# A change to a kernel

A Trainium2 kernel in raw Bass. Each change is traced through the code before it is run; then its result is given, and at the end why.

## The inputs

From the reference program:

~~~python
D_MODEL = 1024
BATCH = 1
SEQ = 1024
DEPTH = 1
DEC_BATCH = 8
DEC_SEQ = 16
PAST_LEN = 512
CHUNK = 64
Q_BLOCK = 128
MIX_DIM = D_MODEL
SSD_WIDTH = MIX_DIM // 2
SSD_HEADDIM = 64
SSD_HEADS = SSD_WIDTH // SSD_HEADDIM
SSD_GROUPS = 2
SSD_HPG = SSD_HEADS // SSD_GROUPS
SSD_STATE = 128
SSD_CONV = 4
SSD_CHUNK = CHUNK
SSD_CONV_DIM = SSD_WIDTH + 2 * SSD_GROUPS * SSD_STATE
DA_WIDTH = MIX_DIM - SSD_WIDTH
DA_DK = 64
DA_DV = 2 * DA_DK
DA_HEADS = DA_WIDTH // DA_DV
REL_BUCKETS = 32
REL_MAX_DIST = 128
D_FF = ((8 * D_MODEL // 3 + 127) // 128) * 128
FFN_CONV = 3
EPS = 1e-6
IN_DIM = SSD_WIDTH + SSD_CONV_DIM + SSD_HEADS + 3 * DA_WIDTH
SPLITS = [SSD_WIDTH,
          SSD_WIDTH + SSD_CONV_DIM,
          SSD_WIDTH + SSD_CONV_DIM + SSD_HEADS,
          SSD_WIDTH + SSD_CONV_DIM + SSD_HEADS + DA_WIDTH,
          SSD_WIDTH + SSD_CONV_DIM + SSD_HEADS + 2 * DA_WIDTH]
kernel_name = 'hybrid_ssd_diffattn_streaming_encoder_step'
~~~

The reference program's inputs, by name, type and shape:

~~~text
x_prompt: float32 [1, 1024, 1024]
x_sample: float32 [8, 16, 1024]
c_prompt: float32 [1, 1024]
c_sample: float32 [8, 1024]
cache_k: float32 [1, 8, 512, 4, 128]
cache_v: float32 [1, 8, 512, 4, 128]
state_ssm: float32 [1, 8, 8, 64, 128]
state_ssm_conv: float32 [1, 8, 3, 1024]
state_ffn_conv: float32 [1, 8, 2, 5632]
w_ada: float32 [1, 1024, 6144]
b_ada: float32 [1, 6144]
norm_mix_w: float32 [1, 1024]
w_in: float32 [1, 1024, 3080]
ssm_conv_w: float32 [1, 4, 1024]
ssm_conv_b: float32 [1, 1024]
ssm_dt_bias: float32 [1, 8]
ssm_a_log: float32 [1, 8]
ssm_d: float32 [1, 8]
ssm_norm_w: float32 [1, 512]
lambda_q1: float32 [1, 64]
lambda_k1: float32 [1, 64]
lambda_q2: float32 [1, 64]
lambda_k2: float32 [1, 64]
attn_subln_w: float32 [1, 128]
rel_bias: float32 [32, 4]
w_out: float32 [1, 1024, 1024]
norm_ffn_w: float32 [1, 1024]
w_up: float32 [1, 1024, 5632]
ffn_conv_w: float32 [1, 3, 5632]
ffn_conv_b: float32 [1, 5632]
w_down: float32 [1, 2816, 1024]
final_norm_w: float32 [1024]
~~~

## The kernel

This version passes the check below. Parts that the changes do not touch are left out, as marked.

~~~python
from contextlib import ExitStack
import numpy as np
import concourse.bass as bass
from concourse import mybir
F32 = mybir.dt.float32
F32R = mybir.dt.float32r
ALU = mybir.AluOpType
ACT = mybir.ActivationFunctionType
AX = mybir.AxisListType
P = 128
D = 1024
KT = D // P
SEQ, NB, TS, PAST = 1024, 8, 16, 512
T = SEQ + NB * TS
NT = T // P
NPT = SEQ // P
HS, HP, HN = 8, 64, 128
# ... lines 18 to 28 left out
def constants():
# ... lines 30 to 37 left out
    c["upto_p"], c["after_p"] = le, gt
    c["upto_s"], c["after_s"] = le & same, gt & same
# ... lines 40 to 57 left out
    at, cols = 0, {}
# ... lines 59 to 62 left out
def build(nc, a, o):
# ... lines 64 to 74 left out
    cursor = [base]
    def at(name, shape, off, dt=F32):
        n = int(np.prod(shape[1:])) * 4
        assert off + n <= top, (name, off + n - top)
        return nc.alloc_sbuf_tensor_at(name, shape, dt, offset=off)
    def keep(name, shape, dt=F32):
        off = cursor[0]
        cursor[0] = off + (int(np.prod(shape[1:])) * 4 + 31) // 32 * 32
        return at(name, shape, off, dt)
    class Region:
        def __init__(self, off, end):
            self.off, self.end = off, end
        def __call__(self, name, shape, dt=F32):
            off = self.off
            self.off = off + (int(np.prod(shape[1:])) * 4 + 31) // 32 * 32
            assert self.off <= self.end, (name, self.off - self.end)
            return at(name, shape, off, dt)
    CONST = keep("CONST", [P, NCONST])
    def C(name, rows=P, c0=0, c1=None):
        lo, hi = ccols[name]
        return CONST[0:rows, lo + c0:(hi if c1 is None else lo + c1)]
    WR = keep("weights_raw", [P, 3, D])
    wh0_off = cursor[0]
    WH = [keep(f"weights_hi{i}", [P, D], F32R) for i in range(3)]
    WL = [keep(f"weights_lo{i}", [P, D], F32R) for i in range(3)]
    XSQ = [at(f"x_squares_unread{i}", [P, D], cursor[0] - (i + 1) * D * 4) for i in range(2)]
    xr_off = cursor[0]
    XR = keep("x_rows", [P, 2, D])
# ... lines 103 to 110 stand in the diff
    LAM = keep("lambda_terms", [P, 4])
    MX = keep("row_max", [P, 8])
    LS = keep("row_sum", [P, 8])
    RL = keep("row_factor", [P, 8])
    SSY = keep("y_squares", [P, 2 * NT])
    HB = keep("head_vectors", [P, 4, HS])
    DT = keep("dt", [P, NT, HS])
# ... lines 118 to 123 stand in the diff
    EL = at("eps_of_rows", [P, NH * NPT + 1], sm_off + 4 * NH * NPT)
    ESM = keep("decays", [P, 176])
    KEEP_END = cursor[0]
    R1 = cursor[0]
    R2 = R1 + 2 * KT * T * 4
    R3 = R2 + KT * T * 4
    R4 = R3 + 4 * T * 4
    r = Region(xr_off, xr_off + 8192)
    CROW = r("cond_rows", [NCOND, D])
    CROWS = r("cond_silu", [NCOND, D])
    r = Region(R4, R4 + 2 * (XB_W + T) * 4)
    VROW = r("vector_rows", [21, P])
    BROW = r("b_ada_rows", [48, P])
    SROW = r("ssm_conv_rows", [29, D])
# ... lines 138 to 145 left out
    WA = [at(f"w_ada{i}", [P, KT, 512], R1 + off) for i, off in enumerate((2 * HALF, 0, HALF, 3 * HALF))]
    XIN = at("x_T", [P, NT, KT, P], R2)
    XBC = at("xbc_T", [P, 8, T], R2)
    ZT = at("z_T", [P, 4, T], R3)
    r = Region(R3, R4)
    UA = [r(f"w_ada_unit{i}", [P, D]) for i in range(4)]
    MRL = r("mod_rows_late", [P, 512])
    GR = at("gate_rows", [NCOND, 2, D], xr_off)
    r = Region(R4, top)
    XRAW = r("conv_in", [P, 2, XB_W])
    CACC = r("conv_acc", [P, 2, T])
    WDT = r("w_dt", [P, KT, HS])
    WDTH = r("w_dt_hi", [P, KT, HS], F32R)
    WDTL = r("w_dt_lo", [P, KT, HS], F32R)
    DTROW = r("dt_by_heads", [HS, T])
    CT = r("cond_T", [P, KT, 32])
# ... lines 162 to 167 stand in the diff
    XDE2 = [r("ssd_xdt_end_a", [P, 512]), second("ssd_xdt_end_b", [P, 512])]
    YX2 = [r("ssd_y_a", [P, 512]), second("ssd_y_b", [P, 512])]
    BC2 = [r("ssd_b_cb_a", [P, 4, P]), second("ssd_b_cb_b", [P, 4, P])]
    Y2 = r("ssd_y2", [P, 512])
# ... lines 172 to 177 stand in the diff
    H0 = [XBC[:, pr, 0:SEQ] for pr in range(4)]
    r = Region(R2, R3)
    QT = r("q_T", [P, NH, T])
    KTT = r("k_T", [P, NH, T])
    r = Region(R4, top)
    VTOK = r("v_rows", [P, NT, 512])
    tmpa_off = r.off
    TMPA = r("kv_tmp_a", [P, T])
    BIASP = at("bias_prompt", [P, NH, 256], wh0_off)
    TMPB = at("kv_tmp_b", [P, T], xr_off)
    brev_off = tmpa_off + 4096 + 576
    BREV3 = at("bias_flipped_a", [P, 3, 256], brev_off)
    BIASS = at("bias_sample", [P, 144], brev_off)
    BREV1 = at("bias_flipped_b", [P, 256], xr_off + 4608)
# ... lines 192 to 235 left out
    ff = r.off
# ... lines 237 to 243 left out
    assert r.off >= ff + 4 * (NA + 2) * 4 + 32
    SQJ = at("squares_unread", [P, D], r.off)
# ... lines 246 to 266 left out
    with ctx:
        PS = ctx.enter_context(nc.psum_tensor("PS", [P, 8, 512], F32))
        sems = {}
        def sem(name):
            if name not in sems:
                sems[name] = ctx.enter_context(nc.semaphore(name))
            return sems[name]
# ... lines 274 to 278 left out
        def mark(ins, name):
            count[name] = count.get(name, 0) + 1
            ins.then_inc(sem(name), 1)
        ONCE = {
            "pe_once": ["cond_turned", "setup_turned", "dt_raw", "dt_turned", "tails_turned", "sums", "state_turned", "yo_rows", "bias_turned", "bias_s_turned", "ffn_turned"],
            "dve_once": ["cond_T", "bias_vec", "dt_by_heads", "dt_n", "dta", "sums_out", "tail_rows", "state_rows", "bias_ready", "bias_s"],
            "act_once": ["cond_silu", "dt_ln", "decays", "ssy_sd"],
        }
        def once(name):
            of = next(k for k, v in ONCE.items() if name in v)
            return sem(of), ONCE[of].index(name) + 1
# ... lines 290 to 357 left out
        x_all = [a["x_prompt"][0, j * P:(j + 1) * P, :] for j in range(NPT)] + \
# ... lines 359 to 390 left out
        PROMPT_AT = [WORK.index(("p", t)) for t in range(NH * NPT)]
# ... lines 392 to 439 left out
        def _(sp):
# ... lines 441 to 458 left out
            setup(HB[:, 0, :], a["ssm_dt_bias"].to_broadcast([P, HS]))
            setup(HB[:, 1, :], a["ssm_a_log"].to_broadcast([P, HS]))
            setup(HB[:, 2, :], a["ssm_d"].to_broadcast([P, HS]))
            for i, n in enumerate(("lambda_q1", "lambda_k1", "lambda_q2", "lambda_k2")):
                setup(LQK[:, i, :], a[n].to_broadcast([P, DK]))
# ... lines 464 to 513 left out
        def _(pe):
            ident = C("ident")
            def turn(out, src, rows=P):
                return pe.transpose(out, src, C("ident", rows, 0, rows))
            pe.wait_ge(sem("cond_in"), 48)
            pe.wait_ge(*once("cond_silu"))
# ... lines 520 to 538 left out
            def ada_sum(c):
                pe.wait_ge(sem("ada_row"), c + 1)
                for k in range(4):
                    mm = pe.matmul(PS[:, ADA_BANKS[c], k * NCOND:(k + 1) * NCOND], MR[:, c % 2, k * P:(k + 1) * P],
                                   C("cond_sum"), start=True, stop=True)
                mm.then_inc(sem("ada_summed"), 1)
            def ada_products(c):
# ... lines 546 to 548 left out
                if c == 3:
                    pe.wait_ge(sem("xT_dve"), NT)
                    pe.wait_ge(sem("xT_act"), NT)
# ... lines 552 to 558 left out
            pe.wait_ge(*once("cond_T"))
# ... lines 560 to 594 left out
            def late_sum(s):
# ... lines 596 to 599 left out
                if s < 2:
                    for half in range(2):
                        mm = pe.matmul(PS[0:NCOND, 4 + half, :], C(f"cond_sum{half}"), MRL[:, :], start=True, stop=True)
                else:
                    for k in range(KT):
                        mm = pe.matmul(PS[:, 6, k * NCOND:(k + 1) * NCOND], MRL[:, (k % 4) * P:(k % 4 + 1) * P],
                                       C(f"cond_sum{k // 4}"), start=True, stop=True)
# ... lines 607 to 613 left out
            def first_units(g, half):
                if (g, half) == (0, 0):
                    weights_ready(pe, 0)
                if (g, half) == (1, 0):
                    pe.wait_ge(sem("xT_dve"), NT)
                    pe.wait_ge(sem("xT_act"), NT)
                if (g, half) == (2, 0):
                    pe.wait_ge(sem("ada_sum_out"), 2)
                cols = slice(g * TG, (g + 1) * TG)
                for k in HALVES[half]:
# ... lines 624 to 627 left out
                    for n in range(2):
# ... lines 629 to 631 left out
                        ws = slice(k * P, (k + 1) * P)
# ... lines 633 to 667 left out
            for g in range(NG):
                mm = products(PS[0:HS, 4 + g, 0:TG],
# ... lines 670 to 673 left out
            pe.wait_ge(*once("dt_by_heads"))
            for j in range(NT):
                mm = turn(PS[:, 7, j * HS:(j + 1) * HS], DTROW[:, j * P:(j + 1) * P], HS)
# ... lines 677 to 682 left out
            pe.wait_ge(*once("dta"))
            for j in range(NT):
                up, af = (C("upto_p"), C("after_p")) if j < NPT else (C("upto_s"), C("after_s"))
                pe.matmul(PS[:, 7, j * 16:j * 16 + 8], up, DTA[:, j, :], start=True, stop=True)
                pe.matmul(PS[:, 7, j * 16 + 8:j * 16 + 16], af, DTA[:, j, :], start=True, stop=True)
            for pr in range(4):
                mm = pe.matmul(PS[:, 7, 144 + pr * NB:144 + (pr + 1) * NB], XD2[0][:, pr * P:(pr + 1) * P],
                               C("inblk"), start=True, stop=True)
            mm.then_inc(sem("pe_once"), 1)
            in_unit(11)
            def ssd_in(j):
                cols = slice(j * P, (j + 1) * P)
# ... lines 695 to 698 left out
                else:
                    pe.wait_ge(sem("proj_out"), 36)
                    pe.wait_ge(sem("xbc_silu"), 8)
                    pe.wait_ge(*once("tail_rows"))
                    pe.wait_ge(*once("sums_out"))
                for k in range(4):
                    turn(PS[:, 0, k * P:(k + 1) * P], XBC[:, k, cols])
                for k in range(4):
                    turn(PS[:, 1, k * P:(k + 1) * P], ZT[:, k, cols])
                for g in range(2):
                    turn(PS[:, 2, g * P:(g + 1) * P], XBC[:, 4 + g, cols])
                for g in range(2):
                    mm = pe.matmul(PS[:, 2, (2 + g) * P:(3 + g) * P], XBC[:, 4 + g, cols], XBC[:, 6 + g, cols],
                                   start=True, stop=True)
                mm.then_inc(sem("ssd_in"), 1)
# ... lines 714 to 722 stand in the diff
                XD, XDE, BC = XD2[j % 2], XDE2[j % 2], BC2[j % 2]
                pe.wait_ge(sem("ssd_m"), j + 1)
                if j >= 1:
                    pe.wait_ge(sem("ssd_state"), j)
                for h in range(HS):
                    mm = pe.matmul(PS[:, 5, h * HP:(h + 1) * HP], SEG[:, j % 2, h, :], XD[:, h * HP:(h + 1) * HP],
                                   start=True, stop=True)
                if 1 <= j < NPT:
                    for g in range(2):
                        mm = pe.matmul(PS[:, 6, g * 256:(g + 1) * 256], XBC[:, 6 + g, cols],
                                       HT[:, g * 256:(g + 1) * 256], start=True, stop=True)
                if j < NPT:
                    pe.wait_ge(sem("xde"), j + 1)
# ... lines 736 to 738 left out
                mm.then_inc(sem("ssd_out"), 1)
            ssd_in(0)
            for j in range(NPT):
                ssd_in(j + 1)
                ssd_out(j)
            pe.wait_ge(sem("ssd_state"), NPT)
            pe.wait_ge(sem("ssd_read"), NT)
# ... lines 746 to 748 left out
            def h0_turn(pr):
                pe.wait_ge(sem(f"h0_in{pr}"), 16)
                if pr == 0:
                    pe.wait_ge(*once("state_rows"))
                    pe.wait_ge(sem("z_rows"), NT)
# ... lines 754 to 759 left out
            for pr in range(4):
# ... lines 761 to 770 left out
                if pr == 0:
                    pe.wait_ge(sem("xde"), NT)
                    pe.wait_ge(sem("seg_exp"), NT)
                else:
                    pe.wait_ge(sem("h_new"), pr)
                for half in range(2):
                    mm = pe.matmul(PS[:, 3 + half, :], XDE2[0][:, pr * P:(pr + 1) * P],
                                   SEG[:, 1, 4 * half:4 * half + 4, :], start=True, stop=True)
                mm.then_inc(sem("h_add"), 1)
            ssd_out(NPT)
# ... lines 781 to 786 left out
            pe.wait_ge(sem("bc_rows"), NT)
            pe.wait_ge(sem("h_new"), 4)
            def kv_turn(i):
# ... lines 790 to 793 left out
                for j in range(NT):
# ... lines 795 to 803 left out
            def bias_turns():
                pe.wait_ge(sem("bias_in"), 16 * (2 + 2 * NH))
                pe.wait_ge(sem("y_cols"), NT)
                for h in range(NH):
                    mm = pe.matmul(PS[:, 3 + 4 * (h // 2), (h % 2) * 256:(h % 2 + 1) * 256], C("flip"),
                                   BREV3[:, h, :] if h < 3 else BREV1[:, :], start=True, stop=True)
                mm.then_inc(sem("pe_once"), 1)
            def bias_s_turn():
                pe.wait_ge(*once("bias_ready"))
                pe.matmul(PS[:, 3, 0:144], C("flip16"), BREVS[:, :], start=True, stop=True)\
# ... lines 814 to 830 left out
            def scores(w):
                h, i = PROMPT[WORK[w][1]]
                if w == 0:
                    pe.wait_ge(sem("proj_out"), 72)
                    pe.wait_ge(*once("bias_s"))
# ... lines 836 to 899 left out
            def attn_values_s(w):
# ... lines 901 to 905 left out
                for k in range(5):
                    for h in range(NH):
                        rhs = VC[:, k, h * P:(h + 1) * P] if k < 4 else VTOK[:, NPT, h * P:(h + 1) * P]
# ... lines 909 to 931 left out
            def o_sum(i):
# ... lines 933 to 935 left out
                pe.matmul(PS[:, 6 + i % 2, 0:TG], C("ones"), SQ[:, i % 4, :], start=True, stop=False)
                g, h = divmod(i, NH)
                for q in range(3):
                    j = 3 * g + q
                    row = h * NPT + TILE_ORDER.index(j) if j < NPT else NH * NPT
                    mm = pe.matmul(PS[:, 6 + i % 2, q * P:(q + 1) * P], EL[:, row:row + 1].to_broadcast([P, P]), ident,
                                   start=False, stop=q == 2)
                mm.then_inc(sem("o_sum"), 1)
            for g in range(3):
                for f in range(KT):
# ... lines 946 to 954 left out
                    for jj in range(3):
                        for half in range(2):
                            if f == 0 and g >= 1:
                                pe.wait_ge(sem("mix_out"), 6 * (g - 1) + 2 * jj + half + 1)
                            lhs = slice((3 * g + jj) * P, (3 * g + jj + 1) * P)
                            ws = slice(half * 512, (half + 1) * 512)
# ... lines 961 to 1004 left out
            for s, (kind, grp, i) in enumerate(MIXED):
                n = N_MIXED + s
                weights_ready(pe, n)
                if kind == "u":
                    if i == 0:
                        pe.wait_ge(sem("h_lo"), NT)
# ... lines 1011 to 1019 left out
                for jj in range(3):
                    for half in range(2):
                        if f == 0 and gg >= 1:
                            pe.wait_ge(sem("down_out"), 6 * (gg - 1) + 2 * jj + half + 1)
                        lhs = slice(jj * P, (jj + 1) * P)
                        ws = slice(half * 512, (half + 1) * 512)
# ... lines 1026 to 1046 left out
        def _(ve):
            def ch(ins):
                step(ve, ins, "dve_step")
# ... lines 1050 to 1052 left out
            ve.wait_ge(*once("cond_turned"))
            out(ve.tensor_copy(CT[:, :, 0:NCOND], PS[:, 0, 0:72].rearrange("p (k c) -> p k c", k=KT)), "dve_once")
# ... lines 1055 to 1062 left out
            def setup_cols():
# ... lines 1064 to 1068 left out
                ve.wait_ge(*once("setup_turned"))
# ... lines 1070 to 1072 left out
                out(ve.tensor_copy(BVEC[:, :], PS[0:NH, 1, 0:384]), "dve_once")
# ... lines 1074 to 1079 left out
            def ada_out(c):
                ve.wait_ge(sem("ada_summed"), c + 1)
                sec, k0 = c % 2, 4 * (c // 2)
                out(ve.tensor_tensor(SCOL[:, sec, k0:k0 + 4, :],
                                     PS[:, ADA_BANKS[c], 0:4 * NCOND].rearrange("p (k c) -> p k c", k=4),
                                     BCOL[:, 8 * sec + k0:8 * sec + k0 + 4].unsqueeze(2).to_broadcast([P, 4, NCOND]),
                                     ALU.add),
                    "ada_sum_out")
            def scale_cols(dst, sec, v0, k0=0, k1=KT, name="dve_step"):
                out(ve.scalar_tensor_tensor(out=dst[:, k0:k1, :], in0=SCOL[:, sec, k0:k1, :], scalar=1.0,
                                            in1=VCOL[:, v0 + k0:v0 + k1].unsqueeze(2).to_broadcast([P, k1 - k0, NCOND]),
                                            op0=ALU.add, op1=ALU.mult), name)
            def modulate(g, ks):
                for k in ks:
                    n = 3 if g < 2 else 2
                    cols = slice(g * TG, g * TG + n * P)
# ... lines 1096 to 1099 left out
                    if g == 2:
                        mark(ve.tensor_tensor(lo, x, hi, ALU.subtract), "mod_lo")
                        continue
                    ch(ve.scalar_tensor_tensor(out=x, in0=x, scalar=AM[:, k, 0:1], in1=hi, op0=ALU.mult, op1=ALU.subtract))
                    mark(ve.tensor_scalar(lo, x, SCOL[:, 0, k, 0:1], None, ALU.add), "mod_lo")
            def modulate_sample(half):
                ks = slice(4 * half, 4 * half + 4)
                x4 = XIN[:, NPT, ks, :].rearrange("p k (b t) -> p k b t", b=NB)
                ch(ve.tensor_tensor(x4, x4, AM[:, ks, 1:NCOND].unsqueeze(3).to_broadcast([P, 4, NB, TS]), ALU.mult))
                out(ve.tensor_tensor(x4, x4, SCOL[:, 0, ks, 1:NCOND].unsqueeze(3).to_broadcast([P, 4, NB, TS]), ALU.add),
                    "mod_sample")
            def sample_lo(half):
                ks = slice(4 * half, 4 * half + 4)
                ve.wait_ge(sem("mod_hi"), MOD_NO["sample", half])
                mark(ve.tensor_tensor(HL[:, ks, SEQ:T], XIN[:, NPT, ks, :], HH[:, ks, SEQ:T].bitcast(F32), ALU.subtract),
# ... lines 1115 to 1170 left out
            def late_out(s):
# ... lines 1172 to 1176 left out
                else:
                    out(ve.tensor_tensor(SCOL[:, s, :, :], PS[:, 6, 0:KT * NCOND].rearrange("p (k c) -> p k c", k=KT),
                                         BCOL[:, 8 * s + 8:8 * s + 16].unsqueeze(2).to_broadcast([P, KT, NCOND]),
# ... lines 1180 to 1183 left out
            out(ve.tensor_tensor(WDTL[:, :, :], WDT[:, :, :], WDTH[:, :, :].bitcast(F32), ALU.subtract), "wdt_split")
# ... lines 1185 to 1216 left out
                    late_row(c // 2 + 1)
            scale_cols(AF, 3, 8)
            ve.wait_ge(*once("dt_raw"))
            out(ve.tensor_copy(DTROW[:, :].rearrange("p (g n) -> p g n", g=NG), PS[0:HS, 4:7, 0:TG]), "dve_once")
            ve.wait_ge(*once("dt_turned"))
            ch(ve.tensor_tensor(DT[:, :, :], PS[:, 7, 0:NT * HS].rearrange("p (j h) -> p j h", j=NT),
                                HB[:, 0, :].unsqueeze(1).to_broadcast([P, NT, HS]), ALU.add))
            ve.wait_ge(sem("xbc_silu"), 8)
            ch(ve.tensor_scalar(DTT[:, 0, :, :], DT[:, :, :], -1.0, None, ALU.mult))
            out(ve.tensor_tensor(DTT[:, 1, :, :], DTT[:, 0, :, :], DT[:, :, :], ALU.min), "dve_once")
            ve.wait_ge(*once("dt_ln"))
            ch(ve.scalar_tensor_tensor(out=DT[:, :, :], in0=DT[:, :, :], scalar=0.0, in1=DTT[:, 1, :, :],
                                       op0=ALU.max, op1=ALU.add))
# ... lines 1230 to 1235 stand in the diff
            ch(ve.tensor_scalar(LAM[:, 2:3], LAM[:, 2:3], -LAM0, None, ALU.add))
            ch(ve.scalar_tensor_tensor(out=LAM[:, 3:4], in0=C("map2"), scalar=LAM[:, 2:3], in1=C("map1"),
                                       op0=ALU.mult, op1=ALU.add))
# ... lines 1239 to 1244 stand in the diff
            def heads(ap, n=HP):
                return ap.rearrange("p (h n) -> p h n", n=n)
            def ssd_tile_in(j):
                XD, YX = XD2[j % 2], YX2[j % 2]
                ve.wait_ge(sem("ssd_in"), j + 1)
                if j == 1:
                    ve.wait_ge(sem("tails_stored"), 32)
                seg = SEG[:, j % 2, :, :]
                xs = heads(PS[:, 0, :])
                mark(ve.tensor_tensor(heads(XD[:, :]), xs, DT[:, j, :].unsqueeze(2).to_broadcast([P, HS, HP]), ALU.mult),
                     "xd")
                mark(ve.tensor_tensor(heads(YX[:, :]), xs, HB[:, 2, :].unsqueeze(2).to_broadcast([P, HS, HP]), ALU.mult),
                     "ssd_read")
                ve.wait_ge(sem("seg_exp"), j + 1)
                ve.wait_ge(sem("cb_mask"), j + 1)
                s4 = seg.rearrange("p (g r) n -> p g r n", g=2)
                for g in range(2):
                    ins = ve.tensor_tensor(s4[:, g, :, :], s4[:, g, :, :],
                                           CBM[:, g, :].unsqueeze(1).to_broadcast([P, 4, P]), ALU.mult)
                    mark(ins, "dve_step" if g == 0 else "ssd_m")
                again(ve, "ssd_read")
            def ssd_tile_out(j):
                YX = YX2[j % 2]
                if j < NPT:
                    ve.wait_ge(sem("ssd_out"), j + 1)
                if j >= 1:
                    mark(ve.tensor_tensor(heads(Y2[:, :]), heads(PS[:, 6, :]),
                                          ESM[:, j * 16:j * 16 + 8].unsqueeze(2).to_broadcast([P, HS, HP]), ALU.mult),
# ... lines 1273 to 1276 left out
                elif j < NPT:
                    ch(ve.tensor_tensor(heads(HT[:, :]), heads(HT[:, :]),
                                        CD[:, j, :].unsqueeze(2).to_broadcast([P, HS, HP]), ALU.mult))
# ... lines 1280 to 1286 left out
            es = ESM[:, 0:NPT * 16].rearrange("p (j n) -> p j n", j=NPT)
            ch(ve.tensor_tensor(CD[:, :, :], es[:, :, 0:HS], es[:, :, HS:2 * HS], ALU.mult))
            ssd_tile_in(0)
            for j in range(NPT):
                ssd_tile_in(j + 1)
                ssd_tile_out(j)
            ve.wait_ge(*once("state_turned"))
            out(ve.tensor_copy(Y2[:, :], PS[:, 0, :]), "dve_once")
            for pr in range(4):
                if pr % 2 == 0:
                    if pr:
                        ve.wait_ge(sem("h_add"), pr)
                    out(ve.tensor_tensor(SEG[:, 1, :, :], BC2[0][:, pr // 2, :].unsqueeze(1).to_broadcast([P, NB, P]),
                                         C("inblk").unsqueeze(2).to_broadcast([P, NB, P]), ALU.mult), "b_blocks")
                h0 = H0[pr].rearrange("p (b n) -> p b n", b=NB)
                ve.wait_ge(sem("h0_turned"), pr + 1)
                mark(ve.tensor_tensor(h0, h0, ESM[:, 144 + pr * NB:144 + (pr + 1) * NB].unsqueeze(2)
                                      .to_broadcast([P, NB, P]), ALU.mult), "dve_step")
# ... lines 1305 to 1309 left out
            ve.wait_ge(sem("ssd_out"), NT)
            ve.wait_ge(*once("yo_rows"))
            ve.wait_ge(sem("state_stored"), 16)
            ssd_tile_out(NPT)
# ... lines 1314 to 1319 left out
            def y_cols(j):
                ve.wait_ge(sem("yn_turned"), j + 1)
                mark(ve.tensor_tensor(ZT[:, :, j * P:(j + 1) * P], PS[:, 3 + 4 * (j % 2), :].rearrange("p (k n) -> p k n", k=4),
                                      VCOL[:, 16:20].unsqueeze(2).to_broadcast([P, 4, P]), ALU.mult), "y_cols")
            ve.wait_ge(*once("ssy_sd"))
            ch(ve.reciprocal(SSY[:, :], SSY[:, :]))
            y_rows(0)
            for j in range(NT):
                if j + 1 < NT:
                    y_rows(j + 1)
                y_cols(j)
            for i in range(8):
# ... lines 1332 to 1344 left out
                if i == 4:
                    ve.wait_ge(*once("bias_turned"))
# ... lines 1347 to 1350 left out
                    out(ve.tensor_tensor(BIASP[:, :, P:2 * P], BIASP[:, :, P:2 * P],
                                         C("future").unsqueeze(1).to_broadcast([P, NH, P]), ALU.add), "dve_once")
                if i == 5:
                    ve.wait_ge(*once("bias_s_turned"))
                    out(ve.tensor_copy(BIASS[:, :], PS[:, 3, 0:144]), "dve_once")
# ... lines 1356 to 1389 left out
            def combine_s(w):
# ... lines 1391 to 1401 left out
                mark(ve.tensor_scalar(CSEL[:, :], C("pick"), RL[:, 4:5], None, ALU.mult), "combine")
# ... lines 1403 to 1409 left out
            for w in range(NW + 3):
# ... lines 1411 to 1414 left out
                if w == NW:
                    mark(ve.memset(EL[:, NH * NPT:], 0.0), "dve_step")
                    ch(ve.tensor_tensor(EL[:, 0:NH * NPT], L1[:, :], L1[:, :], ALU.mult))
                    ch(ve.tensor_scalar(EL[:, 0:NH * NPT], EL[:, 0:NH * NPT], -1.0, DV * EPS, ALU.add, ALU.mult))
# ... lines 1419 to 1421 left out
            def o_cols(i):
                g, h = divmod(i, NH)
                return h, slice(g * TG, (g + 1) * TG)
# ... lines 1425 to 1436 left out
            def o_low(i):
                h, cols = o_cols(i)
                ve.wait_ge(sem("yo_hi"), i + 1)
                mark(ve.tensor_tensor(YL[:, 4 + h, cols], ORAW[:, i % 4, :], YH[:, h, cols].bitcast(F32),
                                      ALU.subtract), "yo_lo")
# ... lines 1442 to 1450 left out
            mark(ve.tensor_tensor(YL[:, 0:4, 0:TG], ZT[:, :, 0:TG], YH[:, 4:8, 0:TG].bitcast(F32), ALU.subtract),
# ... lines 1452 to 1475 left out
            for g in range(3):
# ... lines 1477 to 1485 left out
                gate_and_add(mix_done, [GMS if 3 * g + jj == NPT else GMP for jj in range(3)], XM[g], XT_, "mix_out", "x_new")
                if g == 0:
                    o_group(2 * NH, NC)
                if g == 1:
                    ve.wait_ge(*once("ffn_turned"))
# ... lines 1491 to 1553 left out
            def late_raw(jj):
                def inc(ins, half):
                    out(ins, "h_raw")
                for half in range(2):
# ... lines 1558 to 1563 left out
                    for k in range(4):
# ... lines 1565 to 1567 left out
                        else:
                            d3 = dst[:, k, :].rearrange("p (b t) -> p b t", b=NB)
                            s3 = src[:, k * P:(k + 1) * P].rearrange("p (b t) -> p b t", b=NB)
                            ch(ve.tensor_tensor(d3, s3, AF[:, k0 + k, 1:NCOND].unsqueeze(2).to_broadcast([P, NB, TS]),
                                                ALU.mult))
                            ins = ve.tensor_tensor(d3, d3, SCOL[:, 2, k0 + k, 1:NCOND].unsqueeze(2)
                                                   .to_broadcast([P, NB, TS]), ALU.add)
# ... lines 1575 to 1578 left out
            def down_sum(gg):
# ... lines 1580 to 1585 left out
                gate_and_add(down_done, [FGS if 3 * gg + jj == NPT else FG for jj in range(3)],
# ... lines 1587 to 1593 left out
            def w_lo(n):
# ... lines 1595 to 1597 left out
                mark(ve.tensor_tensor(WL[n % 3][:, :], WR[:, n % 3, :], WH[n % 3][:, :].bitcast(F32), ALU.subtract),
# ... lines 1599 to 1624 left out
        def _(ac):
            dma_count = {}
            def ch(ins):
                step(ac, ins, "act_step")
# ... lines 1629 to 1635 left out
            def w_hi(n):
# ... lines 1637 to 1641 left out
                mark(ac.activation(WH[n % 3][:, :], WR[:, n % 3, :], ACT.Copy), "w_hi")
            for j in range(NT):
# ... lines 1644 to 1646 left out
            def x_stats(g):
                ac.wait_ge(sem(f"x_in{g}"), 48)
                for j in range(3 * g, 3 * g + 3):
                    if j % 3 == 2:
                        again(ac, "act_step")
                    mark(ac.activation(XSQ[j % 2][:, :].rearrange("p (k n) -> p k n", k=KT), XIN[:, j, :, :], ACT.Square,
                                       accum_out=STAT[:, 48 + j:49 + j]), "act_step")
                again(ac, "act_step")
                mark(ac.activation(STAT[:, 3 * g:3 * g + 3], STAT[:, 48 + 3 * g:51 + 3 * g], ACT.Sqrt, bias=C("eps"),
                                   scale=1.0 / D), "x_sd")
            def x_turned_out(j):
                ac.wait_ge(sem("x_turned"), 2 * j + 2)
                mark(ac.activation(XIN[:, j, 4:8, :], PS[:, 3 + 4 * (j % 2), :].rearrange("p (k n) -> p k n", k=4),
                                   ACT.Copy), "xT_act")
# ... lines 1661 to 1670 left out
            def x2_stats(jj):
                ac.wait_ge(sem("x_new"), 2 * (jj + 1))
                ch(ac.activation(N2J[:, :], X2_ROWS[jj], ACT.Square, accum_out=STAT[:, 48 + jj:49 + jj]))
                mark(ac.activation(STAT[:, jj:jj + 1], STAT[:, 48 + jj:49 + jj], ACT.Sqrt, bias=C("eps"), scale=1.0 / D),
                     "h_sd")
            def h2_split(jj):
                ac.wait_ge(sem("h_raw"), 2 * (jj + 1))
                mark(ac.activation(FH[0][:, :, jj * P:(jj + 1) * P], N2R[0][jj][:, :, :], ACT.Copy), "h_hi")
            def modulated_hi(half):
                for g, k in [(g, k) for g in range(NG) for k in HALVES[half]]:
                    n = 3 if g < 2 else 2
                    cols = slice(g * TG, g * TG + n * P)
                    x = XIN[:, 3 * g:3 * g + n, k, :]
                    hi = HH[:, k, cols].rearrange("p (j n) -> p j n", j=n)
                    if g == 2:
                        ch(ac.activation(x, x, ACT.Identity, scale=AM[:, k, 0:1], bias=SCOL[:, 0, k, 0:1]))
                        mark(ac.activation(hi, x, ACT.Copy), "mod_hi")
                    else:
                        mark(ac.activation(hi, x, ACT.Identity, scale=AM[:, k, 0:1], bias=SCOL[:, 0, k, 0:1]), "mod_hi")
                ks = slice(4 * half, 4 * half + 4)
                ac.wait_ge(sem("mod_sample"), half + 1)
                mark(ac.activation(HH[:, ks, SEQ:T], XIN[:, NPT, ks, :], ACT.Copy), "mod_hi")
# ... lines 1693 to 1695 left out
            load(GR[:, 0, :], a["b_ada"][:, 2 * D:3 * D].to_broadcast([NCOND, D]), "wdt_in")
            load(GR[:, 1, :], a["b_ada"][:, 5 * D:6 * D].to_broadcast([NCOND, D]), "wdt_in")
            load(WDT[:, :, :], a["w_in"][0, :, 1536:1544].rearrange("(k p) n -> p k n", p=P), "wdt_in")
            def in_rows_out(n, g):
                q = IN_ORDER.index((n, g))
                ac.wait_ge(sem("proj"), q + 1)
                src = PS[:, proj_bank(q), 0:TG]
                if n >= 8:
                    mark(ac.activation(ZT[:, n - 8, g * TG:(g + 1) * TG], src, ACT.Silu), "proj_out")
                    return
                R = XRAW[:, n % 2, :]
                c1 = min(TG, SEQ - g * TG)
                ins = ac.activation(R[:, 3 + g * TG:3 + g * TG + c1], src[:, 0:c1], ACT.Copy)
                if c1 < TG:
                    mark(ins, "act_step")
# ... lines 1711 to 1716 stand in the diff
            ac.wait_ge(sem("mod_ready"), 2)
            modulated_hi(1)
            for q in range(6):
                in_rows_out(*IN_ORDER[q])
                if q == 4:
                    w_hi(3)
            xbc_silu(0)
            for n in range(2, 12):
                w_hi(n + 2)
                if n == 10:
                    mark(ac.activation(HB[:, 3, :], HB[:, 1, :], ACT.Exp), "act_step")
                    mark(ac.activation(LAM[:, 0:2], LAM[:, 0:2], ACT.Exp), "act_step")
                    ac.wait_ge(*once("dt_n"))
                    ch(ac.activation(DTT[:, 0, :, :], DTT[:, 1, :, :], ACT.Exp))
# ... lines 1731 to 1736 stand in the diff
                    xbc_silu(n - 1)
            h0_d = a["state_ssm"][0].rearrange("b h p n -> (h p) b n")
            def h0_load(pr):
                load(H0[pr].rearrange("p (b n) -> p b n", b=NB), h0_d[pr * P:(pr + 1) * P, :, :], f"h0_in{pr}")
            ac.wait_ge(*once("sums_out"))
            out(ac.activation(ESM[:, :], SM[:, :], ACT.Exp), "act_once")
            def ssd_squares(j):
                ac.wait_ge(sem("ssd_y"), j + 1)
                for g in range(2):
                    ch(ac.activation(YSQ[:, :, :], ZT[:, 2 * g:2 * g + 2, j * P:(j + 1) * P], ACT.Square,
                                     accum_out=SSY[:, 2 * j + g:2 * j + g + 1]))
            for j in range(NT):
                ac.wait_ge(sem("ssd_in"), j + 1)
                if j == 1:
                    ac.wait_ge(sem("tails_stored"), 32)
                if j >= 2:
                    ac.wait_ge(sem("ssd_state"), j - 1)
                mark(ac.activation(BC2[j % 2][:, :, :], PS[:, 2, :].rearrange("p (g n) -> p g n", g=4), ACT.Copy),
                     "bc_rows")
                ac.wait_ge(sem("seg"), j + 1)
                mark(ac.activation(SEG[:, j % 2, :, :], PS[:, 3:5, :].rearrange("p b (h n) -> p (b h) n", n=P), ACT.Exp),
# ... lines 1758 to 1763 stand in the diff
                h0_load(pr)
            ssd_squares(NT - 2)
            for pr in range(4):
                ac.wait_ge(sem("h0_turned"), pr + 1)
                if pr:
                    ac.wait_ge(sem("yo"), pr)
                mark(ac.activation(H0T[:, :, :], PS[:, 0:2, :].rearrange("p b (h n) -> p (b h) n", n=P), ACT.Copy), "h0_T")
            ssd_squares(NT - 1)
            phase_end(ac, "ssd")
            out(ac.activation(SSY[:, :], SSY[:, :], ACT.Sqrt, bias=C("eps"), scale=1.0 / 256), "act_once")
            for n in range(12, 24):
                if n + 2 < N_OUT0:
                    w_hi(n + 2)
# ... lines 1777 to 1781 left out
                for g in range(NG):
# ... lines 1783 to 1785 left out
                    cols = slice(g * TG, (g + 1) * TG)
                    if i < 0:
                        ins = ac.activation(QT[:, n - 12, cols], src, ACT.Copy, scale=DK ** -0.5)
                    elif i < 4:
                        ins = ac.activation(KTT[:, i, cols], src, ACT.Copy)
                    else:
                        ins = ac.activation((TMPA if i % 2 == 0 else TMPB)[:, cols], src, ACT.Copy)
                    mark(ins, "proj_out")
            PSF = PS[:, :, :].rearrange("p b n -> p (b n)")
            def y_hi(g):
                cols = slice(g * TG, (g + 1) * TG)
                mark(ac.activation(YH[:, 4:8, cols], ZT[:, :, cols], ACT.Copy), "y_hi")
# ... lines 1798 to 1815 left out
            def key_out(b, h):
# ... lines 1817 to 1819 left out
                mark(ac.activation(KTS[:, h, :], PS[:, aux_bank(("key", b, h)), :], ACT.Copy), "keys_out")
            def o_cols(b, bank, name):
                mark(ac.activation(OT[:, :, SEQ + b * TS:SEQ + (b + 1) * TS],
                                   PS[:, bank, 320:448].rearrange("p (h n) -> p h n", h=NH)[:, :, 0:TS], ACT.Copy), name)
            def turn_out(w, piece):
# ... lines 1825 to 1830 left out
                mark(ac.activation(ATB[t % 2][:, c0:c1], PS[:, bank, 0:c1 - c0], ACT.Copy), "turn_out")
            def turn_out_s(w):
                b, bank = WORK[w][1], aux_bank(("turn", w, 0))
                ac.wait_ge(sem("aux"), USE["turn", w, 0] + 1)
                if b >= 1:
                    ac.wait_ge(sem("aux"), USE["values", SAMPLE_AT[b - 1], 0] + 1)
                    o_cols(b - 1, bank, "act_step")
                else:
                    ac.wait_ge(sem("q_blocks"), 1)
                mark(ac.activation(ATS[:, :, :, 0:TS], PS[:, bank, 0:320].rearrange("p (k h n) -> p k h n", k=5, h=NH),
                                   ACT.Copy), "turn_out")
            def o_out(w):
# ... lines 1843 to 1845 left out
                mark(ac.activation(OT[:, h, i * P:(i + 1) * P], PS[:, aux_bank(("values", w, 0)), 0:P], ACT.Copy), "o_out")
# ... lines 1847 to 1868 left out
            def o_ln(i):
                ac.wait_ge(sem("o_sum"), i + 1)
                mark(ac.activation(RST[:, i, :], PS[:, 6 + i % 2, 0:TG], ACT.Ln, bias=C("eps"), scale=1.0 / DV), "o_ln")
            def o_rstd(i0, i1):
                again(ac, "o_ln")
                mark(ac.activation(RST[:, i0:i1, :], RST[:, i0:i1, :], ACT.Exp, scale=-0.5), "o_rstd")
            def o_hi(i):
                g, h = divmod(i, NH)
                ac.wait_ge(sem("yo_raw"), i + 1)
                mark(ac.activation(YH[:, h, g * TG:(g + 1) * TG], ORAW[:, i % 4, :], ACT.Copy), "yo_hi")
            for jj in range(3):
                load(XM[0][jj], x_all[jj], f"rows_in{jj}")
            load(GMP[:, :], gates_d[0, 0:1, :].to_broadcast([P, D]), "gm_in")
# ... lines 1882 to 1941 left out
            def last_sd(jj, n):
                out(ac.activation(STAT[:, 36 + jj:36 + jj + n], STAT[:, 44 + jj:44 + jj + n], ACT.Sqrt, bias=C("eps"),
                                  scale=1.0 / D), "y_sd")
            def late_fetch(jj):
                load(XR[:, jj % 2, :], x2_tile(6 + jj), f"xr_in{jj % 2}")
            def late_stats(jj):
# ... lines 1948 to 1950 left out
                out(ac.activation(STAT[:, jj:jj + 1], STAT[:, 48 + jj:49 + jj], ACT.Sqrt, bias=C("eps"),
                                  scale=1.0 / D), "h_sd")
            def late_split(jj):
                ac.wait_ge(sem("h_raw"), 2 * (6 + jj + 1))
                mark(ac.activation(FH[1][:, :, jj * P:(jj + 1) * P], N2R[1][jj], ACT.Copy), "h_hi")
            def g_hi(grp, i):
# ... lines 1957 to 1961 left out
                mark(ac.activation(GH[i % 2][:, :], GT[f][:, gg, :], ACT.Copy), "g_hi")
# ... lines 1963 to 1971 left out
            for i, (u, g) in enumerate(UP_ORDER):
# ... lines 1973 to 1982 left out
                mark(ac.activation(U[:, 2 + g * TG:2 + (g + 1) * TG], PS[:, up_bank(i), 0:TG], ACT.Copy), "up_out")
# ... lines 1984 to 1996 left out
            for s, (kind, grp, i) in enumerate(MIXED):
                n = N_MIXED + s
                w_hi(n + 2)
                if kind == "u":
# ... lines 2001 to 2014 left out
                    mark(ac.activation(U[:, 2:258], src[:, 0:256], ACT.Copy), "act_step")
                    mark(ac.activation(smp[:, :, 2:2 + TS], src[:, 256:TG].rearrange("p (b t) -> p b t", b=NB),
                                       ACT.Copy), "act_step")
                    if i % 2 == 0:
                        ins = ac.activation(V[:, 0:TG], src, ACT.Identity, scale=tap, bias=FFNC[:, f, 3:4])
                    else:
                        ins = ac.activation(V[:, 0:TG], src, ACT.Copy, scale=tap)
# ... lines 2022 to 2029 left out
                if (kind, grp) == ("d", 0):
# ... lines 2031 to 2037 left out
                    if i == SPLIT_AT[2]:
                        load(FG[:, :], gates_d[1, 0:1, :].to_broadcast([P, D]), "fg_in")
                        load(FNW[:, :], a["final_norm_w"].rearrange("(o d) -> o d", o=1).to_broadcast([P, D]), "fg_in")
# ... lines 2041 to 2062 left out
        def _(gp):
            def w_lo(n):
# ... lines 2065 to 2069 left out
                mark(gp.tensor_tensor(WL[n % 3][:, :], WR[:, n % 3, :], WH[n % 3][:, :].bitcast(F32), ALU.subtract), "w_lo")
            def store(dst, src, name):
                gp.dma_start(dst, src).then_inc(sem(name), 16)
            gp.wait_ge(*once("bias_vec"))
            store(bias_d[:, :], BVEC[:, :], "bias_out")
            w_lo(0)
            w_lo(1)
            def norm_tile(n0, jj, raw, hi, lo):
                gp.wait_ge(sem("h_hi"), n0 + jj + 1)
                c0 = jj * P
                mark(gp.tensor_tensor(lo[:, :, c0:c0 + P], raw[jj][:, :, :],
                                      hi[:, :, c0:c0 + P].bitcast(F32), ALU.subtract), "h_lo")
            for n in range(12):
                w_lo(n + 2)
                if n in (1, 3):
# ... lines 2085 to 2097 stand in the diff
            store(o["ssm_conv_sample"][0].rearrange("b t c -> (b t) c"), TAILR[3:27, :], "tails_stored")
            gp.wait_ge(sem("tails_stored"), 32)
            def store_state():
                gp.wait_ge(*once("state_rows"))
                store(o["ssm_prompt"][0, 0].rearrange("(q h) p n -> (h p) q n", q=4),
                      Y2[:, :].rearrange("p (q n) -> p q n", q=4), "state_stored")
            for j in range(NT):
                mask = C("upto_p" if j < NPT else "upto_s").unsqueeze(1).to_broadcast([P, 2, P])
                gp.wait_ge(sem("bc_rows"), j + 1)
# ... lines 2107 to 2112 stand in the diff
                mark(gp.tensor_tensor(XDE2[j % 2][:, :].rearrange("p (h n) -> p h n", h=HS),
# ... lines 2114 to 2121 stand in the diff
                gp.wait_ge(sem("h_new"), pr + 1)
                store(hs_d[pr * P:(pr + 1) * P, :, :], H0[pr].rearrange("p (b n) -> p b n", b=NB), "h_stored")
            gp.wait_ge(sem("h_stored"), 64)
            gp.wait_ge(sem("state_stored"), 16)
            phase_end(gp, "ssd")
            store(BREV3[:, :, :], bass.AP(bias_d.tensor, 0, [[1, P], [384, 3], [1, 256]]), "bias_in")
            store(BREV1[:, :], bass.AP(bias_d.tensor, 3 * 384, [[1, P], [1, 256]]), "bias_in")
            for h in range(NH):
                for m in range(2):
                    r0 = 32 * h + TS * m
                    store(BREVS[r0:r0 + TS, :], bass.AP(bias_d.tensor, h * 384 + 112, [[1, TS], [1, 144]]), "bias_in")
            kp_d = o["k_prompt"][0, 0].rearrange("(j p) h n -> p j h n", p=P)
            ks_d = o["k_sample"][0].rearrange("b t h n -> (b t) h n")
            for n in range(12, 24):
# ... lines 2136 to 2138 left out
                if 0 <= h < NH:
                    gp.wait_ge(sem("kv_rows"), h + 1)
                    rows = (TMPA if h % 2 == 0 else TMPB)[:, :].rearrange("p (j n) -> p j n", j=NT)
                    store(kp_d[:, :, h, :], rows[:, 0:NPT, :], f"k_stored{h % 2}")
                    store(ks_d[:, h, :], rows[:, NPT, :], f"k_stored{h % 2}")
# ... lines 2144 to 2146 left out
            store(o["v_prompt"][0, 0].rearrange("(j p) h n -> p j (h n)", p=P), VTOK[:, 0:NPT, :], "v_stored")
            store(o["v_sample"][0].rearrange("b t h n -> (b t) (h n)"), VTOK[:, NPT, :], "v_stored")
# ... lines 2149 to 2166 left out
            for g in range(3):
                for f in range(KT):
                    if (g, f) > (0, 0):
                        w_lo(N_OUT0 + g * KT + f + 2)
                    if g == 0 and f in (3, 5):
                        y = f // 2
                        cols = slice(y * TG, (y + 1) * TG)
                        gp.wait_ge(sem("y_hi"), y + 1)
                        mark(gp.tensor_tensor(YL[:, 0:4, cols], ZT[:, :, cols], YH[:, 4:8, cols].bitcast(F32), ALU.subtract),
# ... lines 2176 to 2182 left out
            y_rows = [o["y_prompt"][0, j * P:(j + 1) * P, :] for j in range(NPT)] + \
# ... lines 2184 to 2189 left out
            def g_lo(grp, i):
                gp.wait_ge(sem("g_hi"), DN0[grp] + i + 1)
                gg, f = divmod(i, FT)
                mark(gp.tensor_tensor(GL[i % 2][:, :], GT[f][:, gg, :],
                                      GH[i % 2][:, :].bitcast(F32), ALU.subtract), "g_lo")
# ... lines 2195 to 2235 left out
    arrays, ins, outs = {}, {}, {}
# ... lines 2237 to 2239 left out
        ins[name] = nc.dram_tensor(f"in_{name}_dram", arr.shape, _mybir.dt.from_np(arr.dtype), kind="ExternalInput").ap()
# ... lines 2241 to 2245 left out
~~~

## The check

Each version is built for the chip and then run in the instruction-level simulator with its race detector on. The run must end, and the outputs must be finite and agree with the reference within bounds. A version can fail by a data race, a semaphore race, a deadlock, NaN or inf, wrong values, a read of memory that it has not written, or a refusal by the build. The simulator fills memory that was never written with NaN and refuses most reads of bytes that still belong to an earlier tile.

## Change 1, to the kernel above

~~~diff
--- before.py
+++ after.py
@@ -103,8 +103,10 @@
     VCOL = keep("vector_cols", [P, 21])
     BCOL = keep("b_ada_cols", [P, 48])
     SCOL = keep("mod_cols", [P, 4, KT, NCOND])
+    am_off = cursor[0]
     AM = keep("scale_mix_cols", [P, KT, NCOND])
     AF = keep("scale_ffn_cols", [P, KT, NCOND])
+    AFTER = [at(f"after_rounded{i}", [P, P], cursor[0] + 4 * 8 * 29 * i, F32R) for i in range(2)]
     SSMC = keep("ssm_conv_cols", [P, 8, 29])
     TAIL = keep("ssm_conv_tails", [P, 8, 27])
     STAT = keep("stats", [P, 64])
@@ -118,6 +120,8 @@
     DTA = keep("dt_a", [P, NT, HS])
     dtt_off = cursor[0]
     DTT = keep("dt_tmp", [P, 2, NT, HS])
+    DTAH = at("dt_a_hi", [P, NT, HS], am_off, F32R)
+    DTAL = at("dt_a_lo", [P, NT, HS], dtt_off + NT * HS * 4)
     sm_off = cursor[0]
     SM = keep("decay_logs", [P, 176])
     L1 = at("row_sum_1", [P, NH * NPT], sm_off)
@@ -162,6 +166,7 @@
     BVEC = r("bias_by_distance", [NH, 384])
     TAILR = at("ssm_tail_rows", [27, D], xr_off)
     r = Region(R4, top)
+    SEGH = at("ssd_decay_hi", [P, 2, HS, P], r.off, F32R)
     SEG = r("ssd_decay", [P, 2, HS, P])
     second = Region(xr_off, xr_off + 8192)
     XD2 = [r("ssd_xdt_a", [P, 512]), second("ssd_xdt_b", [P, 512])]
@@ -172,6 +177,7 @@
     CBM = r("ssd_cb", [P, 2, P])
     HT = r("ssd_state_T", [P, 512])
     CD = at("ssd_chunk_decay", [P, NPT, HS], dtt_off)
+    SEGL = at("ssd_decay_lo", [P, HS, P], r.off, F32R)
     H0T = r("h0_T", [P, NB, P])
     YSQ = r("ssd_y_squared", [P, 2, P])
     YOT = HT
@@ -714,9 +720,12 @@
                 pe.wait_ge(sem("dta_upto"), j + 1)
                 if j >= 1:
                     pe.wait_ge(sem("seg_exp"), j)
+                pe.wait_ge(sem("dta_hi"), j + 1)
+                after = AFTER[0 if j < NPT else 1][:, :]
                 for half in range(2):
-                    mm = pe.matmul(PS[:, 3 + half, :], C("after_p" if j < NPT else "after_s"),
-                                   SEG[:, j % 2, 4 * half:4 * half + 4, :], start=True, stop=True)
+                    hs = slice(4 * half, 4 * half + 4)
+                    pe.matmul(PS[:, 3 + half, :], after, SEGH[:, j % 2, hs, :], start=True, stop=False)
+                    mm = pe.matmul(PS[:, 3 + half, :], after, SEGL[:, hs, :], start=False, stop=True)
                 mm.then_inc(sem("seg"), 1)
             def ssd_out(j):
                 cols = slice(j * P, (j + 1) * P)
@@ -1230,6 +1239,8 @@
             ch(ve.scalar_tensor_tensor(out=DTA[:, :, :], in0=DT[:, :, :], scalar=-1.0,
                                        in1=HB[:, 3, :].unsqueeze(1).to_broadcast([P, NT, HS]),
                                        op0=ALU.mult, op1=ALU.mult))
+            ch(ve.tensor_copy(DTAH[:, :, :], DTA[:, :, :]))
+            ch(ve.tensor_tensor(DTAL[:, :, :], DTA[:, :, :], DTAH[:, :, :].bitcast(F32), ALU.subtract))
             out(ve.tensor_copy(XD2[0][:, :].rearrange("p (h n) -> p h n", h=HS),
                                DTA[:, NPT, :].unsqueeze(2).to_broadcast([P, HS, HP])), "dve_once")
             ch(ve.tensor_tensor(LAM[:, 2:3], LAM[:, 1:2], LAM[:, 0:1], ALU.subtract))
@@ -1239,6 +1250,8 @@
             ve.wait_ge(*once("sums"))
             out(ve.tensor_copy(SM[:, :], PS[:, 7, 0:176]), "dve_once")
             ve.wait_ge(*once("tails_turned"))
+            ch(ve.tensor_copy(AFTER[0][:, :], C("after_p")))
+            ch(ve.tensor_copy(AFTER[1][:, :], C("after_s")))
             ve.wait_ge(sem("gates_out"), 32)
             out(ve.tensor_copy(TAILR[:, :].rearrange("p (a n) -> p a n", a=2), PS[0:27, 4:6, :]), "dve_once")
             ve.wait_ge(*once("decays"))
@@ -1711,6 +1724,13 @@
                     smp = R[:, 3 + SEQ:XB_W].rearrange("p (b t) -> p b t", b=NB)
                     ins = ac.activation(smp[:, :, 3:3 + TS], src[:, c1:TG].rearrange("p (b t) -> p b t", b=NB), ACT.Copy)
                 mark(ins, "proj_out")
+            def decay_terms_hi(j):
+                if j >= 2:
+                    ac.wait_ge(sem("ssd_out"), j - 1)
+                for h in range(HS):
+                    ins = ac.activation(SEGH[:, j % 2, h, :], C("upto_p" if j < NPT else "upto_s"), ACT.Copy,
+                                        scale=DTAH[:, j, h:h + 1].bitcast(F32))
+                    mark(ins, "act_step" if h < HS - 1 else "dta_hi")
             def xbc_silu(c):
                 ac.wait_ge(sem("conv"), c + 1)
                 mark(ac.activation(XBC[:, c, :], CACC[:, c % 2, :], ACT.Silu, bias=SSMC[:, c, 4:5]), "xbc_silu")
@@ -1731,6 +1751,10 @@
                     out(ac.activation(DTT[:, 1, :, :], DTT[:, 0, :, :], ACT.Ln, bias=1.0), "act_once")
                 if 2 <= n < 8:
                     ac.wait_ge(sem("tails"), n - 1)
+                if n == 11:
+                    ac.wait_ge(*once("dta"))
+                    decay_terms_hi(0)
+                    decay_terms_hi(1)
                 for g in range(NG):
                     in_rows_out(n, g)
                 if n < 9:
@@ -1758,6 +1782,8 @@
                      "seg_exp")
                 mark(ac.activation(ZT[:, :, j * P:(j + 1) * P], PS[:, 1, :].rearrange("p (k n) -> p k n", k=4), ACT.Copy),
                      "z_rows")
+                if 1 <= j < NPT:
+                    decay_terms_hi(j + 1)
                 if j >= 2:
                     ssd_squares(j - 2)
             for pr in range(4):
@@ -2085,13 +2111,12 @@
                     gp.wait_ge(sem("ada_sum_out"), 4 + n // 2 + 1)
                     store(gates_d[n // 2], GR[:, n // 2, :], "gates_out")
             def decay_terms(j):
-                if j >= 2:
-                    gp.wait_ge(sem("ssd_out"), j - 1)
-                mark(gp.tensor_tensor(SEG[:, j % 2, :, :], C("upto_p" if j < NPT else "upto_s").unsqueeze(1).to_broadcast([P, HS, P]),
-                                      DTA[:, j, :].unsqueeze(2).to_broadcast([P, HS, P]), ALU.mult), "dta_upto")
+                if j >= 1:
+                    gp.wait_ge(sem("seg"), j)
+                mark(gp.tensor_tensor(SEGL[:, :, :], C("upto_p" if j < NPT else "upto_s").unsqueeze(1).to_broadcast([P, HS, P]),
+                                      DTAL[:, j, :].unsqueeze(2).to_broadcast([P, HS, P]), ALU.mult), "dta_upto")
             gp.wait_ge(*once("dta"))
             decay_terms(0)
-            decay_terms(1)
             gp.wait_ge(sem("bias_out"), 16)
             gp.wait_ge(*once("tail_rows"))
             store(o["ssm_conv_prompt"][0, 0], TAILR[0:3, :], "tails_stored")
@@ -2107,6 +2132,8 @@
                 if j >= 1:
                     gp.wait_ge(sem("ssd_m"), j)
                 mark(gp.tensor_tensor(CBM[:, :, :], BC2[j % 2][:, 2:4, :], mask, ALU.mult), "cb_mask")
+                if j < NPT:
+                    decay_terms(j + 1)
                 gp.wait_ge(sem("xd"), j + 1)
                 if j >= 2:
                     gp.wait_ge(sem("ssd_out"), j - 1)
@@ -2114,8 +2141,6 @@
                                       XD2[j % 2][:, :].rearrange("p (h n) -> p h n", h=HS),
                                       ESM[:, j * 16 + 8:j * 16 + 16].unsqueeze(2).to_broadcast([P, HS, HP]), ALU.mult),
                      "xde")
-                if 1 <= j < NPT:
-                    decay_terms(j + 1)
             store_state()
             hs_d = o["ssm_sample"][0].rearrange("b h p n -> (h p) b n")
             for pr in range(4):
~~~

### Trace

1. The diff, in order.
 - `AFTER` is two F32R [128,128] tiles (512 B per partition) at the offset of `SSMC` and 928 B later. `am_off` is recorded.
 - `DTAH` lies on `AM`, and `DTAL` on the second half of `DTT`.
 - `SEGH` is an F32R alias of `SEG`.
 - `SEGL` is F32R [128,8,128] at the `r.off` where `H0T` is then allocated.
 - PE: the segment product becomes two matmuls per bank (3, 4), with a new wait on `dta_hi`.
 - DVE: writes of `DTAH`, `DTAL` and `AFTER`.
 - ACT: `decay_terms_hi`, called for 0 and 1 at n == 11, then for j+1.
 - Pool: `decay_terms` writes `SEGL` and waits on `seg`. The early call for 1 goes, and the rest move between `cb_mask` and the wait on `xd`.

2. Does `AFTER` destroy live columns? `SSMC` is 8*29*4 = 928 B, so `AFTER[0]` covers 512 B of it. `AFTER[1]` starts at `TAIL` (864 B) and also fits. DVE writes them after `ve.wait_ge(*once("tails_turned"))`, when PE has turned the tails, and after its earlier `ve.wait_ge(sem("xbc_silu"), 8)`, when ACT has used the last conv bias. PE reads `AFTER` after its wait on `tail_rows`, an increment of a later DVE copy. Both directions close on the printed lines.

3. `DTAH` needs 9*8*4 = 288 B; `AM` is 8*9*4 = 288 B. The `AM` reads in `modulated_hi` precede the eight `xbc_silu` increments on ACT. `DTAL` begins at `dtt_off + 288`; `CD` takes 8*8*4 = 256 B from `dtt_off`, so the two do not meet. `DTT[:, 1]` is last read by the DVE operation forming `DT`, which is before `DTAL`. The `dta` increment follows both new DVE writes, so ACT and Pool see finished values.

4. Are the operands legal? `DTAH`, `SEGH`, `SEGL` and `AFTER` are F32R on the output side, as `WH` and `WL` are. The scale is a [P,1] operand bitcast to F32. Pool touches SBUF only. In each bank the group is `start=True, stop=False`, then `start=False, stop=True`. Banks 3 and 4 each hold one group. The mask is 0 or 1, so the high part stays exact, and the low part restores the remainder. Nothing wrong in value is visible.

5. Does the new order stall? Trip 0: ACT has issued high parts 0 and 1, Pool low part 0. PE forms seg(0); ACT does exp(0); Pool passes `cb_mask`, waits for `seg` 1 and writes low part 1. PE's `ssd_in(1)` needs `dta_upto` 2, `dta_hi` 2 and `seg_exp` 1, all reachable.
 Trip 4: ACT's `decay_terms_hi(5)` waits for `ssd_out` 4, from tile 3. PE issues `ssd_out(3)` before `ssd_in(5)`. That output needs `xde` 4, from Pool's trip 3, and `ssd_m` 4, both earlier.
 Last trip: ACT j=7 makes high part 8, Pool j=7 makes low part 8; `seg` reaches 9. There is no cycle here.

6. Is the moved `SEGH` slot safe? High part j+1 overwrites slot (j+1)%2, read by PE in `ssd_out(j-1)`. The wait `ac.wait_ge(sem("ssd_out"), j - 1)` inside the function, taken at argument j+1, asks for j, which covers that tile. `SEGL` is a single slot; Pool's `seg` wait covers its previous reader. The initial `SEGH` writes cover `XRAW`; the lines that count `tails` on its producer are left out, so that neighbour is not judged.

7. Whose bytes does `SEGL` take the first time? Offsets from R4 under the new names: `SEG` 0-8192, `XD2[0]` to 10240, `XDE2[0]` to 12288, `YX2[0]` to 14336, `BC2[0]` to 16384, `Y2` to 18432, `CBM` to 19456, `HT` to 21504. `SEGL` therefore occupies 21504-25600.

8. Same region under the earlier names. `XB_W` = 3 + 1024 + 8*19 = 1179, so `XRAW` is 9432 B, padded to 9440. `CACC` (2*1152*4 = 9216) ends at 18656. `WDT`, `WDTH`, `WDTL` (256 each) end at 19424. `DTROW` (4608) ends at 24032. `CT` (8*32*4 = 1024) ends at 25056. `BVEC` ([4,384], 1536) is 25056-26592. The line numbers leave no allocation hidden between these.
 `SEGL` overlaps `DTROW`, `CT` and the first 544 B of `BVEC` on partitions 0 to 3.

9. `DTROW` is read by the PE turns; `dt_turned` precedes `dta`, so it closes. `CT` belongs to the condition products, which are likely over before `dta`.
 `BVEC` is different: its reader is a DMA. Pool issues `store(bias_d[:, :], BVEC[:, :], "bias_out")`. The next visible order on its completion is `gp.wait_ge(sem("bias_out"), 16)`.

10. Where does that wait stand? The printed order is `gp.wait_ge(*once("dta"))`, `decay_terms(0)`, then `gp.wait_ge(sem("bias_out"), 16)`. Call 0 has no `seg` wait, and writes all of `SEGL` before the store's completion is awaited. The DMA page of the Trainium skill says completion is known only from the full increment of the semaphore, so issuing on the same Pool queue orders nothing here.

11. Could another path order it? `dta` comes from DVE, whose printed lines before it wait on PE and ACT events, none on `bias_out`. The wait on `gates_out` 32 in DVE stands after `dta`, and is another semaphore. The `w_lo` body is partly left out, but its role is weights. Before the change, `SEG` lay at 0-8192, clear of `BVEC`, and `H0T`, at the same bytes as `SEGL`, was written only long after the wait. So the early write is newly exposed: a DMA read of `BVEC` and a Pool write of the same bytes without order.

12. Weighing. Queues, slots, rounding and the `AFTER` overlay hold. The one fault is the first `SEGL` write against the `bias_out` store. In time the store has probably long finished, so values may well be right. The race detector, however, judges by order, and none is visible. The forecast is a reported data race; the left-out waits are the remaining doubt.

Verdict before the run: it fails with a data race (chance of passing: 17 in 100).

### Result

The version failed with a data race.

~~~text
RaceCondition: Single-core race (core 0)
WRITE(ssd_decay_lo_132) without proper synchronization with prior op READ(bias_by_distance_116) that updates bias_out to 16, but this WRITE only waited on bias_out >= 0. The prior op is SDMA packets on SWDGE queue 0 (qPoolDynamic) engines 0,1,2,3 (#0 on engine 0).
Prior Instruction I-16259 :  PL DMACopy wait:S[dve_once]>=2 out=[dt.float32@bias_scratch_set:[[384, 4], [1, 384]]] in=[dt.float32@bias_by_distance_116_set:[[384, 4], [1, 384]]] queue=qPoolDynamic mode=Copy oob_is_err=True cce_op=AluOpType.bypass single_packet=False ant_dge_precooked=False  update:S[bias_out]+=16
Current Instruction I-16293 :  PL TensorTensor wait:S[dve_once]>=5 out=[dt.float32r@ssd_decay_lo_132_set:[[1024, 128], [1, 1024]]] in=[dt.float32@CONST_49_set+384:[[1254, 128], [0, 8], [1, 128]], dt.float32@dt_a_lo_80_set:[[72, 128], [1, 8], [0, 128]]] op=AluOpType.mult  update:S[dta_upto]++1
~~~

## Trying a fix

Steps 8 to 10 found this fault: I-16259 is the `BVEC` store, and I-16293 the first `SEGL` write, holding only `dve_once` 5 and `bias_out` 0. The repair needs `bias_out` 16 before `decay_terms(0)`; moving the existing wait keeps the layout.

~~~diff
--- before.py
+++ after.py
@@ -2117,6 +2117,6 @@
                                       DTAL[:, j, :].unsqueeze(2).to_broadcast([P, HS, P]), ALU.mult), "dta_upto")
             gp.wait_ge(*once("dta"))
+            gp.wait_ge(sem("bias_out"), 16)
             decay_terms(0)
-            gp.wait_ge(sem("bias_out"), 16)
             gp.wait_ge(*once("tail_rows"))
             store(o["ssm_conv_prompt"][0, 0], TAILR[0:3, :], "tails_stored")
~~~

The full count of 16 says that the store has read `BVEC`, so the first `SEGL` write follows it. The store was issued much earlier on Pool and waits for nothing after `bias_vec`, so the moved wait closes no cycle; no count or space changes. What remains is a fault that this race hid: likeliest is the first `SEGH` write by ACT over `XRAW`, if a left-out reader of it is ordered only with Pool. Chance of passing: 80 in 100.

The patched version passed the check.

The pass confirms that awaiting `bias_out` 16 ahead of `decay_terms(0)` closes the race; the patched version was not run on a chip. The patch cures the fault with no new wait and keeps the whole change. It gives up only the overlap of the first low part with a store still in flight. Any point on Pool between the store and that call would serve too. The doubt over `XRAW` rested on left-out readers; no race showed there.

## Why change 1 failed

The rule that decides the case, from the DMA page of the Trainium skill, is that only the full semaphore increment shows a DMA finished.

Before the change, `decay_terms` wrote `SEG`, clear of `BVEC`. `H0T` was written only after PE had waited on `xde`, which Pool raises after the `bias_out` wait.

A chip is exposed too: a late store would put decay terms in the bias scratch. Actual corruption is a matter of timing (not run).

The trace in hindsight. The forecast was right, by the reported cause. Steps 7 to 10 decided it, and on `BVEC` they hold: the layouts recount to the stated bytes, with the write ahead of the wait.

Step 6 left the first `SEGH` writes over `XRAW` unjudged, and step 11 left open unseen waits ahead of `dta` that might order the store. The message settles the second: the write carried no `bias_out` ordering. The patched version keeps the `SEGH` writes and passes, so the simulator finds no race there. Step 9 cleared `CT` by its role, since its readers stand in left-out lines; the patched version keeps that overlap too, and no race is reported on it. It also meets no deadlock, which agrees with step 5.

To carry over. When a buffer is laid over an earlier phase's region, add up both layouts in bytes. Then find, for each old tile beneath it, what orders its last use before the first new write, directly or through another engine. For a tile being stored by DMA and then overwritten by an engine's compute instruction, a wait for the store's full count gives that order its start; the store's issue does not.
